# A change to a kernel

A Trainium2 kernel in Tile. Each change is traced through the code before it is run; then its result is given, and at the end why.

## The inputs

From the reference program:

~~~python
D_MODEL = 1024
BATCH = 1
SEQ = 512
DEPTH = 2
DEC_BATCH = 1
DEC_SEQ = 256
PAST_LEN = 128
N_EVEN = (DEPTH + 1) // 2
N_ODD = DEPTH // 2
HY_WIDTH = D_MODEL // 2
HY_SHORT = 3
HY_EMB = 33
HY_BANDS = (HY_EMB - 1) // 2
HY_FILT = 64
HY_INNER = 2
HY_MAX_DECAY = math.log(1e-2) / 0.3
HY_MIN_DECAY = math.log(1e-2) / 1.5
MLA_HEADS = 8
MLA_NOPE = 64
MLA_ROPE = 32
MLA_V = 64
MLA_Q_RANK = 384
MLA_KV_RANK = 256
ROPE_THETA = 10000.0
Q_BLOCK = 128
EVEN_IN = 3 * HY_WIDTH + MLA_Q_RANK + MLA_KV_RANK + MLA_ROPE
EVEN_MIX = HY_WIDTH + MLA_HEADS * MLA_V
CF_WIDTH = D_MODEL // 2
CF_KERNEL = 31
POOL_WIDTH = D_MODEL // 2
POOL_WINDOWS = (2, 4, 8, 16)
POOL_GROUP = POOL_WIDTH // len(POOL_WINDOWS)
ODD_IN = 2 * CF_WIDTH + POOL_WIDTH
ODD_MIX = CF_WIDTH + POOL_WIDTH
D_FF = 4 * D_MODEL
DN_ALPHA = (2 * DEPTH) ** 0.25
DN_BETA = (8 * DEPTH) ** -0.25
LN_EPS = 1e-5
RMS_EPS = 1e-6
kernel_name = 'hyena_mla_conformer_pool_deepnorm_encoder'
_first_inputs = setup_inputs
~~~

The reference program's inputs, by name, type and shape:

~~~text
x_prompt: float32 [1, 512, 1024]
x_sample: float32 [1, 256, 1024]
ev_w_in: float32 [1, 1024, 2208]
hy_conv_w: float32 [1, 3, 1536]
hy_conv_b: float32 [1, 1536]
hy_filt_w1: float32 [1, 33, 64]
hy_filt_b1: float32 [1, 64]
hy_filt_w_inner: float32 [1, 2, 64, 64]
hy_filt_b_inner: float32 [1, 2, 64]
hy_filt_freq: float32 [1, 64]
hy_filt_w_out: float32 [1, 64, 1024]
hy_skip: float32 [1, 512]
mla_q_norm: float32 [1, 384]
mla_w_uq: float32 [1, 384, 768]
mla_kv_norm: float32 [1, 256]
mla_w_ukv: float32 [1, 256, 1024]
ev_w_out: float32 [1, 1024, 1024]
od_w_in: float32 [1, 1024, 1536]
od_b_in: float32 [1, 1536]
cf_dw_w: float32 [1, 31, 512]
cf_dw_b: float32 [1, 512]
cf_ln_g: float32 [1, 512]
cf_ln_b: float32 [1, 512]
pool_w: float32 [1, 4, 128, 128]
pool_scale: float32 [1, 512]
od_w_out: float32 [1, 1024, 1024]
od_b_out: float32 [1, 1024]
ln1_g: float32 [2, 1024]
ln1_b: float32 [2, 1024]
mlp_w1: float32 [2, 1024, 4096]
mlp_w2: float32 [2, 4096, 1024]
ln2_g: float32 [2, 1024]
ln2_b: float32 [2, 1024]
~~~

## The kernel

This version passes the check below. Parts that the changes do not touch are left out, as marked.

~~~python
import math
from contextlib import ExitStack
import numpy as np
import concourse.bass as bass
import concourse.tile as tile
from concourse import mybir
from concourse.masks import make_identity
F32 = mybir.dt.float32
F32R = mybir.dt.float32r
AF = mybir.ActivationFunctionType
ALU = mybir.AluOpType
AX = mybir.AxisListType
P = 128
D = 1024
KD = D // P
LP, LS = 512, 256
T = LP + LS
NT = T // P
SEQS = ((0, LP), (LP, LS))
# ... lines 20 to 28 left out
RC1 = 6.28125
RC2 = float(np.float32(TWO_PI - RC1))
RMAGIC = 12582912.0
# ... lines 32 to 56 stand in the diff
C_BI, C_DW, C_DB, C_CG, C_CBB, C_PS = 57, 69, 193, 197, 201, 205
NCOL = 209
def _feature_units(w):
# ... lines 60 to 67 left out
def _constants():
# ... lines 69 to 71 left out
    decay = np.zeros((8, P, 512), f)
# ... lines 73 to 75 left out
    for s, (off, L) in enumerate(SEQS):
# ... lines 77 to 81 left out
        dec = (np.exp((-t * dl).astype(f).astype(np.float64)) / L).astype(f)
        for e in range(2):
            for j in range(L // 256):
                decay[n] = dec[e::2][128 * j : 128 * j + 128]
                n += 1
        decay[6 + s] = dec[0::2][:128]
        decay[6 + s, 0] = 0.0
# ... lines 89 to 92 left out
        for e in range(2):
            tt = (2 * np.arange(h) + e)[:, None]
            th = np.pi * ((2 * k + 1) * tt % (4 * L)) / (2 * L)
# ... lines 96 to 104 left out
    for off, L in SEQS:
# ... lines 106 to 118 left out
        for off, L in SEQS:
# ... lines 120 to 182 left out
class _Encoder:
    def __init__(self, tc, d, outs):
        self.tc, self.nc, self.d, self.outs = tc, tc.nc, d, outs
        self.n = self.nw = 0
        self.nraw = {}
    def pool(self, name, bufs=1, side=None, space=None, reuse="tile"):
# ... lines 189 to 191 left out
        if space is not None:
# ... lines 193 to 196 left out
    def t(self, pool, shape, tag, dt=F32, bufs=None):
        self.n += 1
        kw = {} if bufs is None else {"bufs": bufs}
        return pool.tile(shape, dt, tag=tag, name=f"{tag}_{self.n}", **kw)
    def bank(self, use):
        tags = use if self.paired else {"a": "as", "b": "bo"}[use]
        return self.t(self.psum, [P, 512], tags[self.turn(use) % len(tags)], bufs=2)
    def bank2(self, tag):
        return self.t(self.psum, [P, 512], tag, bufs=2)
# ... lines 206 to 208 left out
    def hi(self, dst, src, eng="act"):
        if eng == "act":
            self.nc.scalar.activation(dst, src, AF.Copy)
        elif eng == "pool":
            self.nc.gpsimd.tensor_copy(dst, src)
        else:
            self.nc.vector.tensor_copy(dst, src)
    def lo(self, dst, src, hi, eng="dve"):
        e = self.nc.vector if eng == "dve" else self.nc.gpsimd
        e.tensor_tensor(out=dst, in0=src, in1=hi.bitcast(F32), op=ALU.subtract)
    def split(self, h, l, src, he="act", le="dve"):
        self.hi(h, src, he)
        self.lo(l, src, h, le)
    def ring(self):
        self.nw += 1
        return self.rings[self.nw % len(self.rings)]
    def raw(self, pool):
        return self.t(pool, [P, 1024], "raw", bufs=self.nraw[pool])
    def weights(self, src, n=1024, le="dve"):
        with self.tc.high_priority():
            pool = self.ring()
            raw = self.raw(pool)
            self.nc.sync.dma_start(raw[:, :n], src)
            h = self.t(pool, [P, 1024], "wh", F32R)
# ... lines 233 to 250 stand in the diff
        mm(out, a[0], b[1], start=False, stop=False)
        mm(out, a[1], b[0], start=False, stop=stop)
    def col(self, c):
# ... lines 254 to 259 left out
    def feature_tile(self, out, wu, x, off, n):
        wh, wl = (w.rearrange("p (k m) -> p k m", k=KD) for w in wu)
        for k in range(KD):
            xs = [q[:, k % 4, off : off + n] for q in x[k // 4]]
            self.mm3(out, (wh[:, k], wl[:, k]), xs, k == 0, k == KD - 1)
    def quads(self, pool, tag="quad"):
        return [
            tuple(self.t(pool, [P, 4, T], tag, F32R) for _ in range(2)) for _ in range(2)
        ]
    def run(self):
        tc = self.tc
        with self.pool("cp") as self.cp, self.pool("dr", space=bass.MemoryType.DRAM) as self.dr:
# ... lines 272 to 277 left out
            with self.pool("mx", 4, side="right") as mx:
                mix = self.even_mixer(mx)
                tok = tail.enter_context(self.pool("tok"))
                rb = tail.enter_context(self.pool("rb", 3))
                self.rings, self.nraw[rb], self.nw = [ra, ra, rb, rb, rb], 1, 4
                xs = ExitStack()
                xp = xs.enter_context(self.pool("xp", 4))
# ... lines 285 to 295 stand in the diff
                    xp2 = rs.enter_context(self.pool("xp2", 4, side="right"))
# ... lines 297 to 303 stand in the diff
        self.ident = self.t(cp, [P, P], "ident")
        make_identity(nc, self.ident)
        self.load_cols(cp, 0, C_BI)
        self.ones = self.t(cp, [P, P], "ones", F32R)
        nc.scalar.activation(self.ones, self.ident, AF.Copy, scale=0.0, bias=1.0)
    def ln_rows(self, pool, r):
        rows = [self.t(pool, [P, D], f"row{j}") for j in range(2)]
        for j, v in enumerate(rows):
            self.nc.sync.dma_start(v, self.d["rows"][r + j : r + j + 1, :].to_broadcast([P, D]))
        return rows
    def newton(self, out, var, tmp, eng):
        nc = self.nc
        eng.tensor_tensor(out=tmp, in0=out, in1=out, op=ALU.mult)
        nc.vector.tensor_tensor(out=tmp, in0=tmp, in1=var, op=ALU.mult)
        nc.vector.tensor_scalar(out=tmp, in0=tmp, scalar1=-0.5, scalar2=1.5, op0=ALU.mult, op1=ALU.add)
        nc.vector.tensor_tensor(out=out, in0=out, in1=tmp, op=ALU.mult)
    def rstd(self, mv, st):
# ... lines 321 to 326 left out
        nc.vector.tensor_scalar(out=v, in0=v, scalar1=LN_EPS, scalar2=None, op0=ALU.add)
# ... lines 328 to 334 left out
        nc.vector.tensor_scalar(out=t, in0=t, scalar1=-0.5, scalar2=1.5, op0=ALU.mult, op1=ALU.add)
        nc.vector.tensor_tensor(out=r, in0=r, in1=t, op=ALU.mult)
    def stats(self, t, pool):
# ... lines 338 to 340 left out
        for c in range(2):
            nc.vector.bn_stats(st[:, c], self.acc[t][:, c * 512 : c * 512 + 512])
        self.rstd(mv, [st])
        return mv
    def layer_norm(self, t, rows, pool, xq, bank):
        nc = self.nc
        acc, mv = self.acc[t], self.stats(t, pool)
        (g, b), mean, r, nb = rows, mv[:, 0:1], mv[:, 2:3], mv[:, 3:4]
        halves = [slice(h * 512, h * 512 + 512) for h in range(2)]
        fast = halves if FT[6 * self.site + t] == "d" else halves[1:]
        for sl in fast:
            nc.vector.scalar_tensor_tensor(
                out=acc[:, sl], in0=acc[:, sl], scalar=mean, in1=g[:, sl], op0=ALU.subtract, op1=ALU.mult
            )
        if len(fast) == 1:
            nc.vector.tensor_scalar(out=nb, in0=mean, scalar1=r, scalar2=-1.0, op0=ALU.mult, op1=ALU.mult)
            v = acc[:, halves[0]]
            nc.scalar.activation(v, v, AF.Identity, bias=nb, scale=r)
            nc.gpsimd.tensor_tensor(out=v, in0=v, in1=g[:, halves[0]], op=ALU.mult)
            nc.gpsimd.tensor_tensor(out=v, in0=v, in1=b[:, halves[0]], op=ALU.add)
        for sl in fast:
            nc.vector.scalar_tensor_tensor(
                out=acc[:, sl], in0=acc[:, sl], scalar=r, in1=b[:, sl], op0=ALU.mult, op1=ALU.add
            )
        if xq is None:
            for sl in halves:
                nc.sync.dma_start(self.outs[t][:, sl], acc[:, sl])
        if xq is None:
            return
        for h in (1, 0):
            ps = self.bank(bank)
            for j in range(4):
                k = 4 * h + j
                nc.tensor.transpose(ps[:, j * P : j * P + P], acc[:, k * P : k * P + P], self.ident)
            src = ps.rearrange("p (j t) -> p j t", j=4)
            self.split(xq[h][0][:, :, t * P : t * P + P], xq[h][1][:, :, t * P : t * P + P], src)
    def proj_part(self, ps, mix, t, ws, kps, first, last):
        for i, kp in enumerate(kps):
            for j in range(2):
                k = 2 * kp + j
                a = [q[:, k % 4, t * P : t * P + P] for q in mix[k // 4]]
                b = [w[:, j * 512 : j * 512 + 512] for w in ws[kp]]
                self.mm3(ps, a, b, first and i + j == 0, last and i == len(kps) - 1 and j == 1)
    def proj_add(self, ps, t, c):
# ... lines 385 to 392 stand in the diff
        nc = self.nc
        xq = self.quads(xp)
        for c in range(2):
            ws = self.proj_weights("w_eo", c, range(4))
            for t in range(NT):
                nc.sync.dma_start(self.acc[t][:, c * 512 : c * 512 + 512], self.d["xtok"][t][:, c * 512 : c * 512 + 512])
            if c == 1:
                rows = self.ln_rows(lp, 0)
            for t in range(NT):
                ps = self.bank("b")
                self.proj_part(ps, mix, t, ws, range(4), True, True)
                self.proj_add(ps, t, c)
# ... lines 405 to 408 left out
        return xq
    def out_proj_odd(self, odd, xp, lp):
        self.site = 2
# ... lines 412 to 426 stand in the diff
                self.layer_norm(t - LAG, rows, lp, xq, "b")
        norm(1)
        nx = [(4, 1), (5, 1), (4, 0), (5, 0)]
        for i, (t, c) in enumerate(nx):
            if i == 2:
                ws = self.proj_weights("w_oo", 0, (2, 3, 0, 1))
            full(t, c)
            u = 4 - LAG + i
            if u < 4:
                self.layer_norm(u, rows, lp, xq, "b")
# ... lines 437 to 443 stand in the diff
        H = T // 2
        add, sub = ALU.add, ALU.subtract
        with self.pool("ml") as mp:
            def raw_tile():
                return self.t(mp, [P, 1024], "mraw", bufs=RB)
            def up(ms):
                sq, wus = {}, {}
                for off, n in GRP:
                    for m in ms:
                        if m not in sq:
                            wus[m] = self.weights(w1[m])
                            sq[m] = self.t(mp, [P, T], "sq", bufs=SQB)
                        ps = self.bank2("a")
# ... lines 457 to 461 left out
            def halves(tag, src, n=T):
                v = [self.t(mp, [P, n], tag + q, F32R, bufs=2) for q in "hl"]
                self.split(*v, src)
                return [[q[:, i : i + H] for q in v] for i in range(0, n, H)]
            def tt(o, a, b, op, eng=nc.gpsimd):
                eng.tensor_tensor(out=o, in0=a, in1=b, op=op)
            def operands(a, b):
# ... lines 469 to 471 left out
                tt(s[:, :H], a[:, H:], b[:, H:], add, ve[0])
                tt(s[:, H:], s[:, :H], a[:, :H], sub, ve[1])
                tt(a[:, H:], a[:, :H], a[:, H:], sub, ve[2])
                o["A11"], o["S3"] = halves("oa", a)
                o["S1"], o["S2"] = halves("os", s)
                o["A12"], o["A22"] = halves("ob", b)
                tt(b[:, :H], b[:, :H], s[:, H:], sub, ve[3])
                (o["S4"],) = halves("o4", b[:, :H], H)
                return o
            def moving(e):
                def load(c, h):
                    with self.tc.high_priority():
# ... lines 484 to 494 left out
                with self.tc.high_priority():
                    tt(b11, b12, b11, sub)
                    t2 = raw_tile()
# ... lines 498 to 511 left out
            def products(e, ops):
                w = moving(e)
                u = [self.t(mp, [P, 512], f"u{j}") for j in range(3)]
                def product(name):
                    b, pss = next(w), [self.bank2(g) for g in "sbo"]
# ... lines 517 to 531 left out
                if e == 0:
                    for t in range(NT):
                        nc.gpsimd.tensor_scalar(
                            out=self.acc[t], in0=self.acc[t], scalar1=ALPHA, scalar2=None, op0=ALU.mult
                        )
                p1 = product("A11")
                for v, ps in zip(u, p1):
                    nc.scalar.activation(v, ps, AF.Copy)
                if "1" in MU:
                    into(0, 0, p1)
                else:
                    into(0, 0, u, "pool")
                p6 = product("S2")
                if "2" in MU:
                    into(0, 1, p1)
# ... lines 547 to 556 left out
                pss = product("S1")
                into(0, 1, pss)
                into(1, 1, pss)
# ... lines 560 to 566 left out
            for i in (0, 2):
                ops.append(operands(*up(tiles[0][i : i + 2])))
            for e in range(NE - 1):
                down = products(e, ops)
                ops, hid = [], {}
                for i, m in enumerate(tiles[e + 1]):
                    (sq,) = up((m,))
                    if e == NE - 2:
                        hid[m] = [q for q in zip(*halves("oa" if i < 2 else "ob", sq))]
# ... lines 576 to 583 stand in the diff
            else:
                xq = None
            rows = [raw_tile() for _ in range(2)]
            for j, v in enumerate(rows):
                nc.sync.dma_start(v, self.d["rows"][row + j : row + j + 1, :].to_broadcast([P, D]))
            e = NE - 1
            ws = [[self.weights(w2[c, 2 * e + j]) for j in range(2)] for c in range(2)]
            for t in range(NT):
                for c in range(2):
                    ps = self.bank("b")
                    for k in range(4):
                        a = [q[t // 3][:, t % 3 * P : t % 3 * P + P] for q in hid[4 * e + k]]
                        b = [w[:, (k % 2) * 512 : (k % 2) * 512 + 512] for w in ws[c][k // 2]]
                        self.mm3(ps, a, b, k == 0, k == 3)
                    accumulate(t, c, ps)
                self.layer_norm(t, rows, mp, xq, "a")
            return xq
# ... lines 601 to 612 stand in the diff
                    self.load_x(x, eb)
                self.mla_in(x, eb, sp, wu, self.filter_net(eb, sp))
            with self.pool("s2") as sp:
                for tag in S2.split():
                    if tag == "x0":
# ... lines 618 to 625 stand in the diff
        with self.pool("at") as ap:
            self.paired = True
            self.attention(ap, mix[1])
# ... lines 629 to 637 stand in the diff
            ld = self.nc.sync.dma_start(st, self.d["xT"][k, :, :LP])
            if k == AHEAD:
                self.ahead = ld
            self.split(x[k // 4][0][:, k % 4, :LP], x[k // 4][1][:, k % 4, :LP], st)
        for k in range(0, KD, 2):
            st = self.buf(eb).rearrange("p (k t) -> p k t", k=2)
            self.nc.sync.dma_start(st, self.d["xT"][k : k + 2, :, LP:].rearrange("k p t -> p k t"))
            h, l = (q[:, k % 4 : k % 4 + 2, LP:] for q in x[k // 4])
            self.split(h, l, st)
    def filter_net(self, gp, sp):
        nc, d = self.nc, self.d
        self.mats = [None, None]
        h = [self.buf(gp)[:, :n] for off, n in SEQS]
        for v, (off, n) in zip(h, SEQS):
            nc.sync.dma_start(v, d["feats"][:, off : off + n])
        fw = self.buf(gp)[:, : 3 * P].rearrange("p (i m) -> p i m", i=3)
        nc.sync.dma_start(fw, d["filt_w"])
        fb = self.t(sp, [P, 3], "fb")
        freq = self.col(C_FI + 3)
        nc.vector.tensor_scalar(out=fb, in0=self.cols[:, C_FI : C_FI + 3], scalar1=freq, scalar2=None, op0=ALU.mult)
        for i in range(3):
            arg = self.t(sp, [P, T], "fa", bufs=2)
            for v, (off, n) in zip(h, SEQS):
                ps = self.bank("b")
                nc.tensor.matmul(ps[:, :n], fw[:, i], v, start=True, stop=True)
                nc.scalar.activation(arg[:, off : off + n], ps[:, :n], AF.Identity, bias=fb[:, i : i + 1], scale=freq)
            n = self.t(sp, [P, T], "fn", bufs=1)
            nc.vector.tensor_scalar(out=n, in0=arg, scalar1=1.0 / TWO_PI, scalar2=RMAGIC, op0=ALU.mult, op1=ALU.add)
            nc.vector.tensor_scalar(out=n, in0=n, scalar1=RMAGIC, scalar2=None, op0=ALU.subtract)
            nc.vector.scalar_tensor_tensor(out=arg, in0=n, scalar=-RC1, in1=arg, op0=ALU.mult, op1=ALU.add)
            nc.vector.scalar_tensor_tensor(out=arg, in0=n, scalar=-RC2, in1=arg, op0=ALU.mult, op1=ALU.add)
            nc.vector.tensor_scalar(out=arg, in0=arg, scalar1=-3.1415925, scalar2=3.1415925, op0=ALU.max, op1=ALU.min)
            if i < 2:
                h = [self.buf(gp)[:, :n] for off, n in SEQS]
            for v, (off, n) in zip(h, SEQS):
# ... lines 673 to 678 left out
                a = a.rearrange("p (t e) -> p e t", e=2)
                self.hi(v, a)
# ... lines 681 to 701 stand in the diff
        m = [self.t(pool, [P, 2, n], f"m{s}{e}{q}", F32R) for q in "hl"]
# ... lines 703 to 720 stand in the diff
                    a = self.h3[:, col : col + P]
                    dec2 = dec = self.decay(sp, i)
                    i += 1
                    if e == 0 and j == 0:
                        dec2 = self.decay(sp, 6 + s)
                    kk = []
                    for q in range(2):
                        ps = self.bank("b")
                        for c in range(2):
                            nc.tensor.matmul(ps, a, fo[q][c], start=c == 0, stop=c == 1)
                        kv = self.tmp(sp)
                        nc.vector.tensor_tensor(out=kv, in0=ps, in1=(dec, dec2)[q], op=ALU.mult)
                        kk.append(kv)
                    for name, op, dst in (("s", ALU.add, hs), ("d", ALU.subtract, hd)):
                        v = self.tmp(sp)
                        nc.gpsimd.tensor_tensor(out=v, in0=kk[0], in1=kk[1], op=op)
                        if name == "s" and e == 0 and j == 0:
                            nc.vector.scalar_tensor_tensor(
                                out=v[0:1, :], in0=sk, scalar=1.0 / L, in1=v[0:1, :], op0=ALU.mult, op1=ALU.add
                            )
                        hh, hl = (self.buf(gp, F32R) for _ in range(2))
                        self.split(hh, hl, v)
                        dst[e, j] = (hh, hl)
                    yield
            self.mats[s] = [self.matrix(gp, s, e, e, sp) for e in range(2)]
# ... lines 746 to 757 stand in the diff
                ps = self.bank("b")
                mh, ml = self.mats[s][e]
                for j in range(nj):
                    a = [m[:, f, j, kt * P : kt * P + P] for m in (mh, ml)]
                    self.mm3(ps, a, src[e, j], j == 0, j == nj - 1)
# ... lines 763 to 776 stand in the diff
        for tag in S1.split():
            self.t(sp, [P, T], tag, bufs={"sv": 2, "fn": 1, "fa": 2, "ck": 2, "cq": 3}[tag])
        todo = []
        def save(i, v):
            h = self.t(sp, [P, T], "sv", bufs=2)
            self.split(h.bitcast(F32R), v.bitcast(F32R), v)
            for q in range(2):
                nc.sync.dma_start(self.spill[q][:, i], (h, v)[q])
        def squares(ss, sq, first, last):
            with self.tc.high_priority():
                for ps, (off, n) in zip(ss, SEQS):
                    for q in range(2):
                        nc.tensor.matmul(
                            ps[:, :n], self.ones, sq[q][:, off : off + n],
                            start=first and q == 0, stop=last and q == 1,
                        )
        def finish(cf, c0, i0, cnt, ss):
            rs = self.t(sp, [P, T], "fn")
            var = self.t(sp, [P, T], "fa", bufs=2)
            for ps, (off, n) in zip(ss, SEQS):
                nc.vector.tensor_scalar(
                    out=var[:, off : off + n], in0=ps[:, :n], scalar1=1.0 / (cnt * P), scalar2=RMS_EPS,
                    op0=ALU.mult, op1=ALU.add,
# ... lines 800 to 809 left out
        tab = {off: self.buf(eb)[:, :n] for off, n in SEQS}
        for off, n in SEQS:
            nc.sync.dma_start(tab[off], d["ropetab"][2][:, off : off + n])
        st = self.buf(eb)[:, :P]
# ... lines 814 to 819 left out
        for off, n in SEQS:
            ps = self.bank("a")
            self.feature_tile(ps[:, :n], wu, x, off, n)
            nc.vector.tensor_tensor(out=kr[:, off : off + n], in0=ps[:, :n], in1=tab[off][:, :n], op=ALU.mult)
        self.split(kh, kl, kr)
        def rope_key():
            ko = [self.t(sp, [P, T], "sqh", F32R, bufs=2), self.t(sp, [P, T], "sql", F32R, bufs=2)]
            for off, n in SEQS:
                ps = self.bank("a")
                nc.tensor.matmul(ps[:, :n], sel, kh[:, off : off + n], start=True, stop=False)
                nc.tensor.matmul(ps[:, :n], sel, kl[:, off : off + n], start=False, stop=True)
                self.split(*(v[:, off : off + n] for v in ko), ps[:, :n])
            for q in range(2):
                nc.sync.dma_start(self.spill[q][:, 5], ko[q].bitcast(F32))
        for c0, i0, cnt, tag in groups:
            cf = [self.t(sp, [P, T], tag, bufs=cnt) for i in range(cnt)]
            ss = [self.bank("b") for _ in SEQS]
            for i in range(cnt):
                with self.tc.issue_after(self.ahead.ins) if i0 + i == 0 else ExitStack():
                    wu = self.weights(d["w_mla"][i0 + i], le="pool" if WM[i0 + i] == "p" else "dve")
                for off, n in SEQS:
                    ps = self.bank("a")
                    self.feature_tile(ps[:, :n], wu, x, off, n)
# ... lines 843 to 845 left out
                next(side, None)
                if late:
                    squares(*late.pop())
                if todo:
                    finish(*todo.pop())
                sh = self.t(sp, [P, T], "sqh", F32R, bufs=2)
                sl = self.t(sp, [P, T], "sql", F32R, bufs=2)
# ... lines 853 to 855 left out
                self.lo(sl, sq, sh)
                late.append((ss, (sh, sl), i == 0, i == cnt - 1))
            todo.append((cf, c0, i0, cnt, ss))
        squares(*late.pop())
# ... lines 860 to 866 stand in the diff
            w = [self.col(C_CW + 12 * j + m) for j in range(3)]
            for s, (off, n) in enumerate(SEQS):
                ps = self.bank("a")
                self.feature_tile(ps[:, :n], wu, x, off, n)
                v = dst[s]
                nc.scalar.activation(v, ps[:, :n], AF.Identity, bias=self.col(C_CB + m), scale=w[1])
                nc.vector.scalar_tensor_tensor(
# ... lines 874 to 880 stand in the diff
                nc.vector.scalar_tensor_tensor(
                    out=v[:, : n - 1], in0=ps[:, 1:n], scalar=w[2], in1=v[:, : n - 1], op0=ALU.mult, op1=ALU.add
                )
        def gates():
            for c in range(4):
                unit(c, [self.x0[c][:, off : off + n] for off, n in SEQS])
                yield
# ... lines 888 to 894 stand in the diff
                for _ in range(2):
                    next(side, None)
            z.append([])
            for s in range(2):
                zc = conv[s][1]
                nc.gpsimd.tensor_tensor(out=zc, in0=zc, in1=conv[s][2], op=ALU.mult)
                z[c].append(zc)
        for _ in side:
            pass
        self.zT = []
        for s, (off, L) in enumerate(SEQS):
            zt = {}
            for e in range(2):
                for j in range(L // 256):
                    ps = self.bank("b")
                    for c in range(4):
                        src = z[c][s].rearrange("p (t e) -> p e t", e=2)[:, e, j * P : j * P + P]
                        nc.tensor.transpose(ps[:, c * P : c * P + P], src, self.ident)
                    zh, zl = (self.buf(eb, F32R) for _ in range(2))
                    self.split(zh, zl, ps)
                    zt[e, j] = (zh, zl)
            self.zT.append(zt)
# ... lines 917 to 958 stand in the diff
            pss = [self.bank("a") for c in range(4)]
            for e in range(2):
                for c, ps in enumerate(pss):
                    n = 0
                    for kt in range(nj):
                        for f in range(2):
                            a = [y[:, c * P : c * P + P] for y in Y[s][kt][2 * e + f]]
                            b = [m[:, f, kt] for m in inv[e]]
                            self.mm3(ps[:, e * h : e * h + h], a, b, n == 0, n == 2 * nj - 1)
                            n += 1
            for c, ps in enumerate(pss):
                x0 = self.x0[c][:, off : off + L].rearrange("p (t e) -> p e t", e=2)
                V.tensor_tensor(out=x0, in0=x0, in1=ps[:, :L].rearrange("p (e t) -> p e t", e=2), op=ALU.mult)
                src = self.x0[c][:, off : off + L]
                self.split(mix[0][:, c, off : off + L], mix[1][:, c, off : off + L], src)
    def attention(self, ap, mix):
# ... lines 975 to 982 left out
        for r in range(2):
            tb = self.t(ap, [P, T], f"tab{r}")
            nc.sync.dma_start(tb, d["ropetab"][r])
            tab.append(tb)
# ... lines 987 to 990 left out
        def prep(hd):
            p, o = hd // 2, hd % 2
            if o == 0:
                w[p] = self.weights(d["w_qk"][p], le="pool" if p or QW[0] == "p" else "dve")
                wk = [v[:, 768:].rearrange("p (k m) -> p k m", k=2) for v in w[p]]
                for off, n in SEQS:
                    ps = self.bank("a")
# ... lines 998 to 1031 left out
        V = [self.t(ap, [P, NT, 4, 192], f"V{q}", F32R) for q in range(2)]
        for t in range(NT):
# ... lines 1034 to 1037 left out
            src = ps.rearrange("p (j o n) -> p j o n", j=4, o=2)
# ... lines 1039 to 1045 left out
        for hd in range(8):
# ... lines 1047 to 1056 left out
            if p < 3:
                d0, dr = (self.t(self.dr, [1, T], n, bufs=2) for n in ("r0", "rd"))
# ... lines 1059 to 1065 left out
                nc.sync.dma_start(rb[64 * o : 64 * o + 64], dr.to_broadcast([64, T]))
            if o == 1:
                if p < 3:
                    nc.gpsimd.tensor_tensor(out=op, in0=op, in1=rb, op=ALU.mult)
                for off, L in ((0, T),) if p < 3 else SEQS:
# ... lines 1071 to 1074 left out
                    self.split(*(m[:, p, off : off + L] for m in mix), o_)
    def attend(self, ap, V, K, q, dg, op, rs, p, o, off, L):
        nc = self.nc
        t0 = off // P
        po = self.bank("o")
        for j in range(t0, t0 + L // P):
            ps = self.bank("b")
# ... lines 1082 to 1089 left out
            v = [w[:, j, p, 64 * o : 64 * o + P] for w in V]
# ... lines 1091 to 1094 left out
    def odd_mixer(self, x, xp, o2):
        nc, d = self.nc, self.d
        self.load_cols(o2, C_BI, NCOL)
        co = [[self.t(o2, [P, n], f"co{s}{j}") for s, (_, n) in enumerate(SEQS)] for j in range(4)]
        def norm(s):
            self.conformer_norm(o2, [c[s] for c in co], s, mix[0])
        with self.pool("od", side="right") as op:
            hp, df = [], {}
            for step in ORDER.split():
# ... lines 1104 to 1121 stand in the diff
            for c in range(2):
                v = self.t(op, [P, 512], "sg", bufs=2)
                nc.sync.dma_start(v, d["rows"][8:9, c * 512 : c * 512 + 512].to_broadcast([P, 512]))
                nc.scalar.activation(v, v, AF.Copy, scale=1.0 / ALPHA)
                bo.append(v)
            def bias(c, ts):
                with self.tc.issue_after(end.ins):
                    for t in ts:
# ... lines 1130 to 1146 stand in the diff
            nc.gpsimd.memset(hp[:, :PADC], 0.0)
            nc.gpsimd.memset(hp[:, PADC + n :], 0.0)
            pa, pg = (self.bank("a" if j else "b") for _ in range(2))
            self.feature_tile(pa[:, :n], wa, x, off, n)
            self.feature_tile(pg[:, :n], wg, x, off, n)
            sg = self.t(op, [P, 512], "sg", bufs=2)
            nc.scalar.activation(sg[:, :n], pg[:, :n], AF.Sigmoid, bias=self.col(C_BI + 2 * j + 1))
            nc.vector.scalar_tensor_tensor(
                out=hp[:, PADC : PADC + n], in0=pa[:, :n], scalar=self.col(C_BI + 2 * j), in1=sg[:, :n],
                op0=ALU.add, op1=ALU.mult,
# ... lines 1157 to 1166 stand in the diff
        for k in range(nv, CK):
            if k == nv:
                nc.scalar.activation(c2, hp[:, k : k + n], AF.Copy, scale=w(k))
            else:
                c3 = self.t(op, [P, 512], "c3", bufs=2)[:, :n]
                nc.scalar.activation(c3, hp[:, k : k + n], AF.Copy, scale=w(k))
                nc.gpsimd.tensor_tensor(out=c2, in0=c2, in1=c3, op=ALU.add)
        for k in range(1, nv):
            v = acc if k < NA[s][j] else c2
            last = nc.vector.scalar_tensor_tensor(
                out=v, in0=hp[:, k : k + n], scalar=w(k), in1=v, op0=ALU.mult, op1=ALU.add
            )
        nc.vector.tensor_tensor(out=co, in0=acc, in1=c2, op=ALU.add)
        return last
    def conformer_norm(self, op, co, s, mix):
        nc = self.nc
        off, L = SEQS[s]
# ... lines 1184 to 1190 stand in the diff
            nc.vector.bn_stats(st[:, t], ps)
        self.rstd(mv, [st[:, t] for t in range(nq)])
        nb = mv[:, 3 * nq :]
        mean = mv[:, : 2 * nq].rearrange("p (n c) -> p n c", c=2)[:, :, 0]
        self.last = nc.vector.scalar_tensor_tensor(
            out=nb, in0=mean, scalar=-1.0, in1=mv[:, 2 * nq : 3 * nq], op0=ALU.mult, op1=ALU.mult
        )
        for t, ps in enumerate(pss):
            v = self.t(op, [P, 512], "nv", bufs=4)
# ... lines 1200 to 1206 stand in the diff
            nc.scalar.activation(si[:, :L], ps[:, :L], AF.Silu, scale=self.col(C_CG + j), bias=self.col(C_CBB + j))
            self.split(mix[0][:, j, off : off + L], mix[1][:, j, off : off + L], si[:, :L])
    def pool_in(self, op, x, g):
        nc, d = self.nc, self.d
        PD = 8
        W = T + 3 * PD
# ... lines 1213 to 1219 stand in the diff
            o = off + PD * (1 + i)
            nc.scalar.activation(u[:, o : o + n], ps[:, :n], AF.Identity, bias=self.col(C_BI + 8 + g))
        rc = self.t(op, [P, T], "rcn", bufs=1)
# ... lines 1223 to 1225 left out
        for lv in range(g + 1):
            a, b = sh[lv]
            nlo, nhi = lo + a, hi - b
            nx = self.t(op, [P, W], "ws", bufs=2)
            nc.gpsimd.tensor_tensor(
                out=nx[:, nlo:nhi], in0=cur[:, nlo - a : nhi - a], in1=cur[:, nlo + b : nhi + b], op=ALU.add
# ... lines 1232 to 1234 left out
        for i, (off, n) in enumerate(SEQS):
            o = off + PD * (1 + i)
            nc.gpsimd.tensor_tensor(out=df[:, off : off + n], in0=cur[:, o : o + n], in1=rc[:, off : off + n], op=ALU.mult)
            end = nc.gpsimd.tensor_tensor(out=df[:, off : off + n], in0=df[:, off : off + n], in1=u[:, o : o + n], op=ALU.subtract)
        return df, end
    def pool_out(self, op, df, g, mix):
# ... lines 1241 to 1244 left out
        for off, n in SEQS:
            ps = self.bank2("o")
            nc.tensor.matmul(ps[:, :n], self.wp[:, g], df[:, off : off + n], start=True, stop=True)
            h, l = (m[:, g, off : off + n] for m in mix)
            sc = self.col(C_PS + g)
            nc.scalar.activation(h, ps[:, :n], AF.Copy, scale=sc)
            nc.vector.scalar_tensor_tensor(
                out=l, in0=ps[:, :n], scalar=sc, in1=h.bitcast(F32), op0=ALU.mult, op1=ALU.subtract
            )
def kernel(**inputs):
# ... lines 1255 to 1262 left out
    outs = []
# ... lines 1264 to 1270 left out
~~~

## The check

Each version is built for the chip and then run in the instruction-level simulator with its race detector on. The run must end, and the outputs must be finite and agree with the reference within bounds. A version can fail by a data race, a semaphore race, a deadlock, NaN or inf, wrong values, a read of memory that it has not written, or a refusal by the build. The simulator fills memory that was never written with NaN and refuses most reads of bytes that still belong to an earlier tile. Tile gives a tile its slot at its first write; tiles of one tag take their slots in the order in which the code first writes them, while other ready work may be reordered; a deadlock over slots is found when the kernel is built.

## Change 1, to the kernel above

~~~diff
--- before.py
+++ after.py
@@ -32,25 +32,27 @@
 LAG = 3
 FOI = 1
 AHEAD = 4
-NZ = 16
+NZ = 4
 MU = '12'
 MS = 'dddd'
 RB = 5
 SB = 1
 SQB = 3
+OW = 'pdpdppdp'
+PW = "dddd"
 FT = 'hhhhhdhdhhhdhhdhhdhhhhhd'
 WM = 'pddddd'
-WH = 'ddppdpddppdd'
+WH = 'dddddpddppdd'
 GC = '000000100000'
 QW = 'pd'
-YL = 'ddddpddpdddd'
-PM = 'dpdpdpdpdpdpdpdpdpdpdpppdpdpdpdpdpdp'
 ZL = "dddddd"
 S1 = "sv fn fa ck cq"
-S2 = "x0 tp zc0 zc1"
+S2 = "x0 tp zc zw zc1"
 ORDER = "C0 C1 C2 P3 C3 P2 P1 P0"
 NV = ((20, 20, 22, 23), (23, 23, 23, 23))
 NA = ((40, 40, 40, 40), (40, 40, 40, 40))
+CT = ['oooo', '----']
+NB = 1
 LOW = 0
 GRP = ((0, 384), (384, 384))
 C_CW, C_CB, C_QN, C_KN, C_FI = 0, 36, 48, 51, 53
@@ -233,18 +235,6 @@
             l = self.t(pool, [P, 1024], "wl", F32R)
             self.split(h[:, :n], l[:, :n], raw[:, :n], le=le)
         return h, l
-    def presplit(self, name, src):
-        v = self.t(self.dr, [2, P, 1024], "ps")
-        for q, w in enumerate(self.weights(src)):
-            self.nc.sync.dma_start(v[q], w.bitcast(F32))
-        self.ready[name] = v
-    def load_ready(self, name):
-        with self.tc.high_priority():
-            pool = self.ring()
-            w = [self.t(pool, [P, 1024], g, F32R) for g in ("wh", "wl")]
-            for q, v in enumerate(w):
-                self.nc.sync.dma_start(v.bitcast(F32), self.ready[name][q])
-        return w
     def mm3(self, out, a, b, start, stop):
         mm = self.nc.tensor.matmul
         mm(out, a[0], b[0], start=start, stop=False)
@@ -285,11 +275,7 @@
                 self.acc = [self.t(tok, [P, D], f"acc{t}") for t in range(NT)]
                 with self.pool("l1") as lp:
                     x = self.out_proj_even(mix, xp, lp)
-            d = self.d
-            later = [(("w_oi", i), d["w_oi"][i]) for i in range(12)]
-            later += [(("w_oo", c, kp), d["w_oo"][c, kp]) for c in range(2) for kp in (2, 3, 0, 1)]
-            self.ready = {}
-            x = self.mlp(0, x, 2, xp, later)
+            x = self.mlp(0, x, 2, xp)
             with ExitStack() as rs:
                 with self.pool("o2") as o2:
                     odd = self.odd_mixer(x, xp, o2)
@@ -297,7 +283,7 @@
                     with self.pool("l2") as lp:
                         x = self.out_proj_odd(odd, xp2, lp)
                 xs.close()
-                self.mlp(1, x, 6, None, [])
+                self.mlp(1, x, 6, None)
             tail.close()
     def setup(self):
         nc, cp = self.nc, self.cp
@@ -385,8 +371,6 @@
         av = self.acc[t][:, c * 512 : c * 512 + 512]
         self.nc.vector.scalar_tensor_tensor(out=av, in0=av, scalar=ALPHA, in1=ps, op0=ALU.mult, op1=ALU.add)
     def proj_weights(self, name, c, kps):
-        if name == "w_oo":
-            return {kp: self.load_ready((name, c, kp)) for kp in kps}
         return {kp: self.weights(self.d[name][c, kp]) for kp in kps}
     def out_proj_even(self, mix, xp, lp):
         self.site = 0
@@ -412,15 +396,15 @@
         mix, ws, pss, norm = odd
         xq = self.quads(xp)
         rows = self.ln_rows(lp, 4)
+        for t, ps in enumerate(pss):
+            self.proj_part(ps, mix, t, ws, (0, 1), False, True)
+            self.proj_add(ps, t, 0)
+        ws = self.proj_weights("w_oo", 1, (2, 3, 0, 1))
+        done = []
         def full(t, c):
             ps = self.bank("b")
             self.proj_part(ps, mix, t, ws, (2, 3, 0, 1), True, True)
             self.proj_add(ps, t, c)
-        for t, ps in enumerate(pss):
-            self.proj_part(ps, mix, t, ws, (0, 1), False, True)
-            self.proj_add(ps, t, 0)
-        full(3, 0)
-        ws = self.proj_weights("w_oo", 1, (2, 3, 0, 1))
         for t in range(4):
             full(t, 1)
             if t >= LAG:
@@ -437,7 +421,7 @@
         for t in (4, 5):
             self.layer_norm(t, rows, lp, xq, "b")
         return xq
-    def mlp(self, l, x, row, xp, later):
+    def mlp(self, l, x, row, xp):
         nc = self.nc
         w1, w2 = self.d[f"w1_{l}"], self.d[f"w2_{l}"]
         self.site = 1 + 2 * l
@@ -576,8 +560,6 @@
                     elif i % 2:
                         ops.append(operands(prev, sq))
                     prev = sq
-                    if later:
-                        self.presplit(*later.pop(0))
                     next(down)
             if xp:
                 xq = self.quads(xp)
@@ -601,12 +583,12 @@
     def even_mixer(self, mx):
         nc, d = self.nc, self.d
         x = self.quads(mx)
+        self.quarters = []
         self.spill = [self.t(self.dr, [P, 6, T], f"spill{q}") for q in "hl"]
         with self.pool("eb") as eb:
             self.h3 = self.t(eb, [P, T], "f3", F32R)
             for kt in range(3):
-                for q in range(4):
-                    self.t(eb, [P, 512], f"g{kt}{q}")
+                self.big(eb, f"g{kt}")
             with self.pool("s1") as sp:
                 wu = self.weights(d["w_mla"][5])
                 with self.tc.high_priority():
@@ -618,8 +600,12 @@
                         self.x0 = [self.t(sp, [P, T], f"x0{c}") for c in range(4)]
                     elif tag == "tp":
                         self.tmp(sp)
+                    elif tag == "zc":
+                        self.big(sp, "zc", 2)
+                    elif tag == "zw":
+                        self.big(sp, "zw")
                     else:
-                        self.t(sp, [P, 512 if tag == "zc0" else 256], tag, bufs={"zc0": 8, "zc1": 4}[tag])
+                        self.t(sp, [P, 256], tag, bufs=4)
                 gates = self.hyena_in(x, eb, sp, self.filter_freq(eb, sp))
                 mix = self.quads(mx)
                 self.hyena_freq(eb, sp, mix[0], gates)
@@ -629,9 +615,15 @@
             self.paired = False
         return mix
     def tmp(self, sp):
-        return self.t(sp, [P, 512], "tp", bufs=5)
+        return self.t(sp, [P, 512], "tp", bufs=4)
+    def big(self, pool, tag, bufs=1, dt=F32):
+        return self.t(pool, [P, 4, 512], tag, dt, bufs=bufs)
     def buf(self, pool, dt=F32):
-        return self.t(pool, [P, 512], "zy", dt, bufs=NZ)
+        if not self.quarters:
+            v = self.big(pool, "zy", NZ)
+            self.quarters = [v[:, i] for i in range(4)]
+        v = self.quarters.pop(0)
+        return v if dt == F32 else v.bitcast(dt)
     def load_x(self, x, eb):
         for k in range(KD):
             st = self.buf(eb)
@@ -681,21 +673,22 @@
                 self.lo(v[64:], a[64:], v[64:])
             if i == FOI:
                 self.dec = {}
+                g = [self.big(gp, f"g{kt}") for kt in range(3)]
                 for n, j in enumerate((0, 6, 1, 2, 3)):
-                    self.dec[j] = self.decay(gp, j, f"g{n // 4}{n % 4}")
-                self.fo = [[self.t(gp, [P, 512], f"g2{2 * c + q}", F32R) for q in range(2)] for c in range(2)]
+                    self.dec[j] = self.decay(gp, j, g[n // 4][:, n % 4])
+                self.fo = [[g[2][:, 2 * c + q].bitcast(F32R) for q in range(2)] for c in range(2)]
                 for c, v in enumerate(self.fo):
                     raw = self.buf(gp)
                     nc.sync.dma_start(raw, d["filt_o"][:, c * 512 : c * 512 + 512])
                     self.split(*v, raw)
             yield
-    def decay(self, pool, j, tag=None):
-        if not tag and j in self.dec:
+    def decay(self, pool, j, v=None):
+        if v is None and j in self.dec:
             return self.dec[j]
-        v = self.t(pool, [P, 512], tag) if tag else self.tmp(pool)
+        v = self.tmp(pool) if v is None else v
         self.nc.sync.dma_start(v, self.d["decay"][j])
         return v
-    def matrix(self, pool, s, e, src, sp):
+    def matrix(self, pool, s, e, src, sp, le="pool"):
         L = SEQS[s][1]
         nj = L // 256
         n = nj * L // 2
@@ -703,18 +696,19 @@
         for f in range(2):
             raw = self.tmp(sp)[:, :n]
             self.nc.sync.dma_start(raw, self.d[f"mat{s}"][:, src, f * n : f * n + n])
-            self.split(m[0][:, f], m[1][:, f], raw, "act", "pool")
+            self.split(m[0][:, f], m[1][:, f], raw, "act", le)
         return [v.rearrange("p f (j k) -> p f j k", j=nj) for v in m]
     def filter_freq(self, gp, sp):
         nc, d = self.nc, self.d
         fo = self.fo
         self.G = []
+        sk = self.x0[3][0:1, :512]
+        nc.sync.dma_start(sk, d["skip"])
         i = 0
         for s, (off, L) in enumerate(SEQS):
             nj = L // 256
             hs, hd = {}, {}
-            sk = self.buf(gp)[0:1, :]
-            nc.sync.dma_start(sk, d["skip"])
+            self.quarters = []
             for e in range(2):
                 for j in range(nj):
                     col = off + e * (L // 2) + j * P
@@ -746,12 +740,11 @@
             yield
             self.G.append([])
             for kt in range(nj):
-                self.G[s].append(self.freq(s, kt, hs, hd, lambda q: self.t(gp, [P, 512], f"g{2 * s + kt}{q}"), sp))
+                self.G[s].append(self.freq(s, kt, hs, hd, self.big(gp, f"g{2 * s + kt}"), sp))
                 yield
     def freq(self, s, kt, c_in, s_in, out, sp):
         nc = self.nc
         nj = SEQS[s][1] // 256
-        r = []
         for f, src in ((0, c_in), (1, s_in)):
             pss = []
             for e in range(2):
@@ -763,14 +756,13 @@
                 pss.append(ps)
             odd = self.tmp(sp)
             nc.scalar.activation(odd, pss[1], AF.Copy)
-            lo_, mi_ = out(2 * f), out(2 * f + 1)
+            lo_, mi_ = out[:, 2 * f], out[:, 2 * f + 1]
             nc.vector.tensor_tensor(out=lo_, in0=pss[0], in1=odd, op=ALU.add)
             if f == 0:
                 nc.vector.tensor_tensor(out=mi_, in0=pss[0], in1=odd, op=ALU.subtract)
             else:
                 nc.vector.tensor_tensor(out=mi_, in0=odd, in1=pss[0], op=ALU.subtract)
-            r += [lo_, mi_]
-        return r
+        return out
     def mla_in(self, x, eb, sp, wu, side):
         nc, d = self.nc, self.d
         groups = ((C_QN, 0, 3, "cq"), (C_KN, 3, 2, "ck"))
@@ -860,7 +852,7 @@
         finish(*todo.pop())
     def hyena_in(self, x, eb, sp, side):
         nc, d = self.nc, self.d
-        tmp = [lambda: self.t(sp, [P, 512], "zc0", bufs=8), lambda: self.t(sp, [P, 256], "zc1", bufs=4)]
+        zv = [self.big(sp, "zc", 2) for _ in range(2)]
         z = []
         def unit(m, dst):
             wu = self.weights(d["w_hy"][m], le="pool" if WH[m] == "p" else "dve")
@@ -874,7 +866,7 @@
                     out=v[:, 1:n], in0=ps[:, : n - 1], scalar=w[0], in1=v[:, 1:n], op0=ALU.mult, op1=ALU.add
                 )
                 if GC[m] == "1":
-                    c3 = self.t(sp, [P, 512], "zc0", bufs=8)[:, : n - 1]
+                    c3 = zv[s][:, 0, : n - 1]
                     nc.scalar.activation(c3, ps[:, 1:n], AF.Copy, scale=w[2])
                     nc.gpsimd.tensor_tensor(out=v[:, : n - 1], in0=v[:, : n - 1], in1=c3, op=ALU.add)
                     continue
@@ -888,7 +880,10 @@
         for c in range(4):
             conv = [{}, {}]
             for br in (1, 2):
-                v = [self.t(eb, [P, n], f"ze{s}", bufs=2) if c == 0 else tmp[s]() for s, (_, n) in enumerate(SEQS)]
+                if c == 0:
+                    v = [self.t(eb, [P, n], f"ze{s}", bufs=2) for s, (_, n) in enumerate(SEQS)]
+                else:
+                    v = [zv[br - 1][:, c], self.t(sp, [P, LS], "zc1", bufs=4)]
                 unit(4 * br + c, v)
                 for s in range(2):
                     conv[s][br] = v[s]
@@ -917,42 +912,37 @@
         return gates()
     def hyena_freq(self, gp, sp, mix, gates):
         nc, d = self.nc, self.d
-        tt = lambda e, o, a, b, op: e.tensor_tensor(out=o, in0=a, in1=b, op=op)
-        V, G_ = nc.vector, nc.gpsimd
+        V = nc.vector
+        tt = lambda o, a, b, op: V.tensor_tensor(out=o, in0=a, in1=b, op=op)
+        slot = (0, 3, 2, 1)
         Y, first = [{}, {}], []
-        for s, (off, L) in enumerate(SEQS):
-            for kt in range(L // 256):
-                zr, zm, sr, sm = self.freq(
-                    s, kt, self.zT[s], self.zT[s],
-                    lambda q: self.t(sp, [P, 512], "zc0", bufs=8), sp,
-                )
-                gr, gm, br, bm = self.G[s][kt]
-                yy, u = [], 2 * s + kt
-                for a, b, g, q in ((zr, sr, gr, br), (zm, sm, gm, bm)):
-                    p1 = self.tmp(sp)
-                    p2 = self.tmp(sp)
-                    E = [V if c == "d" else G_ for c in PM[12 * u + 6 * len(yy) :][:6]]
-                    tt(E[0], p1, a, g, ALU.mult)
-                    tt(E[1], p2, b, q, ALU.mult)
-                    tt(E[2], p1, p1, p2, ALU.subtract)
-                    tt(E[3], a, a, q, ALU.mult)
-                    tt(E[4], b, b, g, ALU.mult)
-                    tt(E[5], a, a, b, ALU.add)
-                    yy.append((p1, a, b))
-                (ya, wa, t1), (yb, wb, t2) = yy
-                outs = []
-                for o, a, b, op in (
-                    (t1, ya, yb, ALU.add), (t2, wa, wb, ALU.subtract),
-                    (gr, ya, yb, ALU.subtract), (gm, wa, wb, ALU.add),
-                ):
-                    tt(V, o, a, b, op)
-                    yh, yl = (self.buf(gp, F32R) for _ in range(2))
-                    self.split(yh, yl, o, "act", "pool" if YL[4 * u + len(outs)] == "p" else "dve")
-                    outs.append((yh, yl))
-                Y[s][kt] = outs
-                next(gates)
-            first.append(self.matrix(gp, s, 0, 2, sp))
+        def transform(s, kt, z):
+            return self.freq(s, kt, self.zT[s], self.zT[s], z, sp)
+        def products(s, kt, z, w, ys):
+            g = self.G[s][kt]
+            re, im = slice(0, 2), slice(2, 4)
+            tt(w[:, re], z[:, re], g[:, re], ALU.mult)
+            tt(w[:, im], z[:, im], g[:, im], ALU.mult)
+            tt(w[:, re], w[:, re], w[:, im], ALU.subtract)
+            tt(z[:, re], z[:, re], g[:, im], ALU.mult)
+            tt(z[:, im], z[:, im], g[:, re], ALU.mult)
+            tt(w[:, im], z[:, re], z[:, im], ALU.add)
+            yh, yl = (self.big(*y, F32R) for y in ys)
+            for sl, op in ((re, ALU.add), (im, ALU.subtract)):
+                tt(z[:, sl], w[:, ::2], w[:, 1::2], op)
+                self.split(yh[:, sl], yl[:, sl], z[:, sl])
+            Y[s][kt] = [(yh[:, i], yl[:, i]) for i in slot]
+        z = [transform(0, kt, self.big(sp, "zc", 2)) for kt in range(2)]
         next(gates)
+        products(0, 0, z[0], self.big(sp, "zw"), [(gp, "zy", NZ)] * 2)
+        next(gates)
+        z.append(transform(1, 0, self.big(sp, "zc", 2)))
+        products(0, 1, z[1], self.big(sp, "zw"), [(gp, "zy", NZ)] * 2)
+        first.append(self.matrix(gp, 0, 0, 2, sp, "dve"))
+        next(gates)
+        next(gates)
+        products(1, 0, z[2], self.big(sp, "zw"), ((sp, "zc", 2), (sp, "zw", 1)))
+        first.append(self.matrix(gp, 1, 0, 2, sp, "dve"))
         for s, (off, L) in enumerate(SEQS):
             h, nj = L // 2, L // 256
             inv = [first[s], self.mats[s][1]]
@@ -1104,18 +1094,18 @@
                 j = int(step[1])
                 if step[0] == "C":
                     hp.append(self.conformer_tile(op, x, j))
-                    last = self.conv(op, co[j][0], hp[j][0], j, 0, self.bank2("o"))
+                    last = self.conv(op, co[j][0], hp[j][0], j, 0)
                 else:
                     df[j], end = self.pool_in(op, x, j)
             mix = self.quads(xp)
             for g in (3, 2, 1, 0):
                 self.pool_out(op, df[g], g, mix[1])
-            pair = self.bank2("s")
-            with self.tc.issue_after(end.ins), self.tc.high_priority(LOW):
-                self.conv(op, co[0][1], hp[0][1], 0, 1, pair[:, :LS])
+            for j in range(NB):
+                with self.tc.issue_after(end.ins), self.tc.high_priority(LOW):
+                    self.conv(op, co[j][1], hp[j][1], j, 1)
             norm(0)
             ws = self.proj_weights("w_oo", 0, (2, 3, 0, 1))
-            pss = [self.bank2(g) for g in "bob"]
+            pss = [self.bank("b") for t in range(4)]
             for t, ps in enumerate(pss):
                 self.proj_part(ps, mix, t, ws, (2, 3), True, False)
             bo = []
@@ -1130,17 +1120,15 @@
                         v = self.acc[t][:, c * 512 : c * 512 + 512]
                         nc.gpsimd.tensor_tensor(out=v, in0=v, in1=bo[c], op=ALU.add)
             bias(0, range(4))
-            for j in range(1, 4):
-                if j == 2:
-                    pair = self.bank2("s")
-                with self.tc.issue_after(self.last.ins):
-                    self.conv(op, co[j][1], hp[j][1], j, 1, pair[:, j % 2 * LS : j % 2 * LS + LS])
+            for j in range(NB, 4):
+                with self.tc.issue_after(end.ins if j < 1 else self.last.ins):
+                    self.conv(op, co[j][1], hp[j][1], j, 1)
             bias(1, range(NT))
             bias(0, range(4, NT))
         return mix, ws, pss, norm
     def conformer_tile(self, op, x, j):
         nc, d = self.nc, self.d
-        wa, wg = (self.load_ready(("w_oi", 2 * j + i)) for i in range(2))
+        wa, wg = (self.weights(d["w_oi"][2 * j + i], le="pool" if OW[2 * j + i] == "p" else "dve") for i in range(2))
         hps = []
         for i, (off, n) in enumerate(SEQS):
             hp = self.t(op, [P, n + 2 * PADC], f"hp{i}", bufs=4)
@@ -1157,10 +1145,11 @@
             )
             hps.append(hp)
         return hps
-    def conv(self, op, co, hp, j, s, acc):
+    def conv(self, op, co, hp, j, s):
         nc = self.nc
         n = SEQS[s][1]
         w = lambda k: self.col(C_DW + CK * j + k)
+        acc = self.bank2(CT[s][j])[:, :n] if CT[s][j] != "-" else co
         nc.scalar.activation(acc, hp[:, :n], AF.Identity, scale=w(0), bias=self.col(C_DB + j))
         c2 = self.t(op, [P, n], f"c2{s}", bufs=(2, 3)[s])
         nv = NV[s][j]
@@ -1184,7 +1173,7 @@
         nq = L // P
         st = self.t(op, [P, 4, 6], "st")
         mv = self.t(op, [P, 16], "mv")[:, : 4 * nq]
-        pss, nt = [self.bank2(g) for g in "aaso"[:nq]], []
+        pss, nt = [self.bank("a") for t in range(nq)], []
         for t, ps in enumerate(pss):
             for j in range(4):
                 nc.tensor.transpose(ps[:, j * P : j * P + P], co[j][:, t * P : t * P + P], self.ident)
@@ -1200,7 +1189,7 @@
             nc.scalar.activation(v, ps, AF.Identity, bias=nb[:, t : t + 1], scale=mv[:, 2 * nq + t : 2 * nq + t + 1])
             nt.append(v)
         for j in range(4):
-            ps = self.bank2("a")
+            ps = self.bank("a")
             for t in range(nq):
                 nc.tensor.transpose(ps[:, t * P : t * P + P], nt[t][:, j * P : j * P + P], self.ident)
             si = self.t(op, [P, 512], "si", bufs=2)
@@ -1213,7 +1202,7 @@
         u = self.t(op, [P, W], "up", bufs=2)
         for a, b in ((0, PD), (PD + LP, 2 * PD + LP), (W - PD, W)):
             nc.gpsimd.memset(u[:, a:b], 0.0)
-        wu = self.load_ready(("w_oi", 8 + g))
+        wu = self.weights(d["w_oi"][8 + g], le="pool" if PW[g] == "p" else "dve")
         for i, (off, n) in enumerate(SEQS):
             ps = self.bank("a")
             self.feature_tile(ps[:, :n], wu, x, off, n)
~~~

### Trace

1. Hunks in order.
- Constants: `NZ` 16 to 4; `OW`, `PW`, `CT`, `NB` added; `YL`, `PM` removed; `S2` gains `zc`, `zw`.
- `presplit`, `load_ready` and `later` go; the odd weights come from `self.weights`.
- `out_proj_odd`: four `pss` instead of three.
- `even_mixer`, `big`, `buf`: tags `g*`, `zy`, `zc`, `zw` become [P,4,512] tiles; `buf` deals out quarters. `tmp` drops to 4 slots.
- `filter_net`, `decay`, `filter_freq`: decays and `fo` lie in quarters of `g`; `sk` moves into `x0[3]`.
- `freq`, `hyena_in`, `hyena_freq`: rewritten on whole tiles.
- `odd_mixer`, `conv`, `conformer_norm`, `pool_in`: PSUM tags, accumulator place, weight loads.

2. Names removed. `self.ready`, `later`, `PM`, `YL` occur in no other printed line; `mlp` is called with four arguments at both sites. `d["w_oi"][i]` and `d["w_oo"][c, kp]` are the sources the presplit used, so the values match. `OW` has 8 letters for 2j+i up to 7, `PW` 4 for g up to 3.

3. `zy` before the filter. `load_x` takes 8+4=12 quarters, three bigs. `tab` and `st` take three quarters of big 4; `filter_net` takes its last quarter, then `h` and `fw` in big 5. Can big 5 ever get big 1's slot? Big 1 is only read by the splits of x, which need nothing later. Big 5 holds one feature tile, `fw` and the two layer-0 outputs; big 6 holds layer 1 and the two `raw`. Both are ordinary chains, so no cycle.

4. `zy` in `filter_freq`. For s=0: 4 (e,j) times 2 names times 2 halves = 16 quarters, exactly 4 bigs, all alive until both `freq` calls. Does anything inside that span need a fifth? `sk` was a `buf`, and it is now in `x0[3]`; decays 4, 5, 7 use `tmp`. None needed. s=1 takes 8 quarters after `freq(0,1)` has read the old ones. The list is then empty.

5. `x0[3]` as scratch. `sk = self.x0[3][0:1, :512]`, written by DMA when the generator starts; the S2 loop has already made `self.x0`. Its last read is s=1, e=0, j=0. `gates()` writes x0[3] only in `hyena_freq`, after `for _ in side: pass`, and writes each sequence in full. The overwrite follows the reads in code order within one tile, so it is ordered.

6. `g` tiles. n=0..3 put decays 0, 6, 1, 2 in g0 and 3 in g1; `fo` fills g2. `G[0][0]` is a new g0, written after the s=0 products with decays; `G[0][1]` likewise g1; `G[1][0]` takes g2 after the last `fo` matmul of s=1. Each old tile is read out first. The tiles made in `even_mixer` are never written and take no slot.

7. `tp` with 4. Worst trip s=1, e=j=0: dec, dec2, kv0, kv1, v, v. The fifth needs dec, read only by kv0; the sixth dec2, read only by kv1. Both are free by then.

8. `zc` in `hyena_in`. `zv[br-1][:, c]` serves c=1..3; c=0 uses `ze`. Does the scratch at `GC[6]` collide? It is `zv[s][:, 0]`, a column no c uses. `zc1` has six tiles on four slots: c3's first needs c1's second factor, dead after its multiply. Closed.

9. `zy` in `hyena_freq`. zT takes 8+4 quarters: Z0, Z1 (s=0), Z2 (s=1). Both s=0 transforms precede `products(0, 0)`, so its two bigs take the spare slot and Z0 or Z1. `products(0, 1)` needs two more; Z2 must go. `transform(1, 0)` reads Z2 before it, and its zc tile needs z[0], finished with `products(0, 0)`. Four Y bigs then fill the tag. No cycle.

10. `products` arithmetic. z = [zr, zm, sr, sm], g = [gr, gm, br, bm]. w becomes [ya, yb, wa, wb]; `w[:, ::2]` = (ya, wa), `w[:, 1::2]` = (yb, wb). Sums give ya+yb, wa+wb; differences ya-yb, wa-wb. `slot` (0,3,2,1) yields ya+yb, wa-wb, ya-yb, wa+wb, the old order. All operands are in SBUF on VectorE, two tensor inputs, same start partition.

11. `products(1, 0)` writes `yl` in tag `zw` with one slot, while `w` is also `zw`. Is this a deadlock? Trip re: the add reads w, then `lo` first writes yl, which needs w's slot. Trip im: the subtract reads w again, after that write in code. The subtract reads w and writes z's im half; it depends on neither yl nor the re split. Only `lo` is held for the slot; the subtract is ready and may be placed ahead of it, after which w is released. So no cycle, though this relies on reordering. yh as fourth-after-zv `zc` needs z[1], dead after `products(0, 1)`.

12. `gates`: four `next` calls, four units. `matrix` for inverse 0 rewrites m00 and m10 after their last transforms.

13. Odd PSUM. With `paired` False, "a" alternates a/s and "b" alternates b/o, two slots each. `norm(0)` holds four a/s banks, freed by the `nv` activations before the back transposes. `pss` holds all four b/o banks; until they are drained, the remaining convs accumulate in `co` (CT[1] is '-'). `pss` is drained first in `out_proj_odd`, and `norm(1)` uses a/s. Each group has its own bank, start on kps (2,3) and stop on (0,1), so no other group's start clears its bits, as the Trainium skill's PSUM page would require.

14. `conv` in `co`: activation fills co, taps add in place, the last add is in place elementwise. `end` and `self.last` are set before use.

15. Space. s2 goes from 43,008 to 49,152 bytes: tp -2,048, zw +8,192. Printed tags: mx 49,152, eb about 87,040, s2 49,152, together 185,344; the Trainium skill's SBUF page gives about 208 KiB (212,992) usable. The sizes of `ra` and the other constants are left out, so the total cannot be formed.

16. Weighing: no certain fault was found. The riskiest access is `yl` on the single `zw` slot, closed by the im subtract being independent of yl; the unseen ring leaves the space residual. A pass is expected.

Verdict before the run: it passes the check (chance of passing: 75 in 100).

### Result

The version passed the check. It also gave the right result on a Trainium2 chip.

## Why change 1 passed

A near version deadlocked:

~~~text
DeadlockException: Deadlock detected!
Tile zy_165_909 (needed by I-1134, InstDMACopy from kernel.py::708) is waiting for a slot of tag 'zy' of pool 'eb' (bufs=4); all of that tag's slots are held by zy_130_769, zy_137_788, zy_144_807, zy_158_890.
Tile o_197_1116 (needed by I-1117, InstMatmult from kernel.py::240) is waiting for a slot of tag 'o' of pool 'ps' (bufs=2); all of that tag's slots are held by o_184_1016, o_194_1098.
Tile b_198_1123 (needed by I-1124, InstMatmult from kernel.py::240) is waiting for a slot of tag 'b' of pool 'ps' (bufs=2); all of that tag's slots are held by b_185_1023, b_195_1105.
[cut]
~~~

From that version to this one (the hunks that bear on the fault; 6 others are left out):

~~~diff
--- before.py
+++ after.py
@@ -701,10 +703,11 @@
         fo = self.fo
         self.G = []
+        sk = self.x0[3][0:1, :512]
+        nc.sync.dma_start(sk, d["skip"])
         i = 0
         for s, (off, L) in enumerate(SEQS):
             nj = L // 256
             hs, hd = {}, {}
-            sk = self.buf(gp)[0:1, :]
-            nc.sync.dma_start(sk, d["skip"])
+            self.quarters = []
             for e in range(2):
                 for j in range(nj):
~~~

The place most easily broken is `zy` in `filter_freq`. For s=0, four (e, j) trips make four halves each, 16 quarters, exactly the four tiles that `NZ = 4` allows. All are still needed by both `freq(0, kt)` calls, which need every trip. `sk = self.x0[3][0:1, :512]` keeps the skip row out of the tag, and `self.quarters = []` starts each sequence on a fresh tile.

The near version took `sk = self.buf(gp)[0:1, :]`, making 17 quarters and five tiles. The message fits: zy_130, 137, 144 and 158 hold every slot, and zy_165 is the fifth. It would hold the last half of the last trip, and, its other quarters being left over, the s=1 skip row. By the diff's header, line 708 of the near version is `nc.sync.dma_start(sk, d["skip"])`; the s=0 row lies in the first of the five tiles, so the waiting InstDMACopy is that of s=1. The four holders cannot be released before the transforms, which need the half in the fifth. The waits on `o` and `b` are likely knock-on; the message is cut.

The rule comes from the code's slot count and the message: a tag of an SBUF or PSUM pool cannot have more tiles alive at once than its bufs. The near version's six other hunks are not printed here and were not run apart from this fault.

The trace in hindsight. Step 4 decided it: 16 quarters, four tiles, and `sk` no longer among them, which is the very count the near version exceeds. The recounts agree: 43,008 to 49,152 bytes for s2, 87,040 for eb, 185,344 together, six `zc1` tiles on four slots. The pass settles the doubt of step 11, that `yl` waits for the one `zw` slot until the second subtract has read `w`, and the space residual of step 15, which rested on left-out pools. Step 3 also leaned on left-out lines for the `zy` count before the filter; the reset of `self.quarters` makes the s=0 count independent of it.

To carry over. When single buffers are merged into whole tiles dealt out by quarters, count the quarters alive together, including small scratch rows and leftovers: one extra quarter pins a whole further slot.
